# A change to a kernel

A Trainium2 kernel in Tile. Each change is traced through the code before it is run; then its result is given, and at the end why.

## The inputs

From the reference program:

~~~python
D_MODEL = 1024
BATCH = 1
SEQ = 1024
DEPTH = 1
DEC_BATCH = 1
DEC_SEQ = 32
PAST_LEN = 128
CHUNK = 64
N_PAST_CHUNKS = 8
ATT_HEADS = 8
ATT_HEAD_DIM = 64
ATT_WIDTH = ATT_HEADS * ATT_HEAD_DIM
MAX_REL = 256
REL_SIZE = MAX_REL + CHUNK
M_HEADS = 4
M_HEAD_DIM = 128
M_WIDTH = M_HEADS * M_HEAD_DIM
CONV_W = 4
D_FF = -(-8 * D_MODEL // (3 * 256)) * 256
IN_WIDTH = 3 * ATT_WIDTH + 4 * M_WIDTH + 2 * M_HEADS + 2 * D_MODEL
EPS = 1e-6
NEG = -1e30
kernel_name = 'hybrid_stream_bandattn_mlstm_step'
_drawn_inputs = setup_inputs
def setup_inputs(seed: int = 0) -> dict:
    key = jax.random.key(seed)
    ks = jax.random.split(key, 32)
    f32 = jnp.float32
    D = D_MODEL
    def nrm(k, shape, scale):
        return jax.random.normal(k, shape, f32) * scale
    pc = min(N_PAST_CHUNKS * CHUNK, PAST_LEN)
    b_if = jnp.concatenate([
        nrm(ks[14], (DEPTH, M_HEADS), 0.1),
        jnp.linspace(3.0, 6.0, M_HEADS, dtype=f32)[None, :] + nrm(ks[15], (DEPTH, M_HEADS), 0.1),
    ], axis=-1)
    return {
        'x_prompt': nrm(ks[0], (BATCH, SEQ, D), 1.0),
        'x_sample': nrm(ks[1], (DEC_BATCH, DEC_SEQ, D), 1.0),
        'cache_k': nrm(ks[2], (DEPTH, DEC_BATCH, pc, ATT_HEADS, ATT_HEAD_DIM), 1.0),
        'cache_v': nrm(ks[3], (DEPTH, DEC_BATCH, pc, ATT_HEADS, ATT_HEAD_DIM), 1.0),
        'state_conv': nrm(ks[4], (DEPTH, DEC_BATCH, CONV_W - 1, 2 * M_WIDTH), 1.0),
        'state_C': nrm(ks[5], (DEPTH, DEC_BATCH, M_HEADS, M_HEAD_DIM, M_HEAD_DIM), 1.0),
        'state_n': nrm(ks[6], (DEPTH, DEC_BATCH, M_HEADS, M_HEAD_DIM), 1.0),
        'state_m': nrm(ks[7], (DEPTH, DEC_BATCH, M_HEADS), 1.0),
        'c_prompt': nrm(ks[8], (BATCH, D), 1.0),
        'c_sample': nrm(ks[9], (DEC_BATCH, D), 1.0),
        'w_ada': nrm(ks[10], (DEPTH, D, 6 * D), 0.5 * D ** -0.5),
        'b_ada': nrm(ks[11], (DEPTH, 6 * D), 0.02),
        'g_mix': 1.0 + nrm(ks[12], (DEPTH, D), 0.02),
        'w_in': nrm(ks[13], (DEPTH, D, IN_WIDTH), D ** -0.5),
        'b_if': b_if,
        'conv_w': nrm(ks[16], (DEPTH, CONV_W, 2 * M_WIDTH), CONV_W ** -0.5),
        'conv_b': nrm(ks[17], (DEPTH, 2 * M_WIDTH), 0.02),
        'rel_bias': nrm(ks[18], (DEPTH, ATT_HEADS, REL_SIZE), 0.5),
        'mh_gain': 1.0 + nrm(ks[19], (DEPTH, M_WIDTH), 0.02),
        'w_br_att': nrm(ks[20], (DEPTH, ATT_WIDTH, D), ATT_WIDTH ** -0.5),
        'w_br_mlstm': nrm(ks[21], (DEPTH, M_WIDTH, D), M_WIDTH ** -0.5),
        'w_out': nrm(ks[22], (DEPTH, D, D), D ** -0.5),
        'g_ffn': 1.0 + nrm(ks[23], (DEPTH, D), 0.02),
        'w_gate_up': nrm(ks[24], (DEPTH, D, 2 * D_FF), D ** -0.5),
        'w_down': nrm(ks[25], (DEPTH, D_FF, D), D_FF ** -0.5),
        'g_final': 1.0 + nrm(ks[26], (D,), 0.02),
    }
def setup_inputs(seed=0):
    import zlib
    import numpy as np
    out = dict(_drawn_inputs(seed))
    spreads = {}
    factors = {'cache_k': 3.1, 'rel_bias': 4.908, 'mh_gain': 28.668, 'g_ffn': 8.0, 'g_final': 7.47}
    for name, (base, spread) in spreads.items():
        noise = np.random.default_rng([zlib.crc32(name.encode()), seed]).standard_normal(out[name].shape)
        drawn = base * np.exp(spread * noise) if base else spread * noise
        out[name] = jnp.asarray(drawn.astype(out[name].dtype))
    for name, factor in factors.items():
        out[name] = (out[name] * factor).astype(out[name].dtype)
    return out
~~~

## The kernel

This version passes the check below. Parts that the changes do not touch are left out, as marked.

~~~python
from contextlib import ExitStack
import concourse.bass as bass
import concourse.tile as tile
from concourse import mybir
from concourse.masks import make_identity
from concourse._compat import with_exitstack
F32 = mybir.dt.float32
F32R = mybir.dt.float32r
BF16 = mybir.dt.bfloat16
AF = mybir.ActivationFunctionType
ALU = mybir.AluOpType
ENG = mybir.EngineType
PSUM = bass.MemoryType.PSUM
DRAM = bass.MemoryType.DRAM
P = 128
D = 1024
S = 1024
TS = 32
T = S + TS
NT = 352
TILES = [(0, NT), (NT, 2 * NT), (2 * NT, 3 * NT)]
KD = D // P
H = 8
DH = 64
MH = 4
DFF = 2816
NF = DFF // P
EPS = 1e-6
BIG = 1e30
WIN = 640
FLEN = 767
NB = 9
NC = NB * MH
QA, KA, VA, QM, KM, VM, OM, GT, GA, GM = 0, 512, 1024, 1536, 2048, 2560, 3072, 3584, 3592, 4616
R_ADA, R_GMIX, R_GFFN, R_GAIN, R_CW, R_CB, R_C = 0, 48, 56, 64, 68, 100, 108
PASSES = ((0, 0), (1, 0), (0, 1))
def col_segments(lo, hi):
    out = []
    if lo < S:
        out.append((0, lo, min(hi, S)))
    if hi > S:
        out.append((1, max(lo, S), hi))
    return out
class Weights:
    def __init__(self):
        self.blocks = []
        self.loaded = self.split_n = self.done = 0
    def add(self, block):
        self.blocks.append(block)
    def advance(self):
        blocks = self.blocks
        n = len(blocks)
        while self.done < n and blocks[self.done][2] == 0:
            self.done += 1
        while True:
            if self.split_n < min(n, self.done + 2) and self.split_n < self.loaded:
                x = blocks[self.split_n]
                x[3] = x[1](x[3])
                self.split_n += 1
            elif self.loaded < min(n, self.split_n + 3):
                x = blocks[self.loaded]
                x[3] = x[0]()
                self.loaded += 1
            else:
                return
    def use(self, w):
        self.advance()
        assert any(w is x for x in self.blocks[self.done:self.split_n])
        return w[3]
    def used(self, w):
        w[2] -= 1
class Side:
    def __init__(self):
        self.jobs = []
        self.later = []
    def start(self, gen, steps, ticks, delay=0):
        job = [gen, steps / ticks, -delay * steps / ticks]
        self.jobs.append(job)
        return job
    def step(self, job):
        try:
            next(job[0])
            return True
        except StopIteration:
            self.jobs.remove(job)
            return False
    def tick(self):
        for job in list(self.jobs):
            job[2] += job[1]
            while job[2] >= 1.0 and job in self.jobs:
                job[2] -= 1.0
                self.step(job)
    def drain(self, job):
        while job in self.jobs:
            self.step(job)
    def flush(self):
        todo, self.later = self.later, []
        for fn in todo:
            fn()
@with_exitstack
def hybrid_stream_step(
# ... lines 102 to 104 left out
    c_prompt, c_sample, w_ada, b_ada, g_mix, w_in, b_if, conv_w, conv_b, rel_row,
    mh_gain, w_br_att, w_br_mlstm, w_out, g_ffn, w_gate_up, w_down, g_final,
    y_prompt, y_sample, new_k_p, new_v_p, new_conv_p, new_C_p, new_n_p, new_m_p,
    new_k_s, new_v_s, new_conv_s, new_C_s, new_n_s, new_m_s,
    dbg=None,
):
    nc = tc.nc
    dbg = dbg or {}
    pe, act, dve, pool, sp = nc.tensor, nc.scalar, nc.vector, nc.gpsimd, nc.sync
    xp, xs_in = x_prompt[0], x_sample[0]
    w_in, w_ada, w_out, w_down = w_in[0], w_ada[0], w_out[0], w_down[0]
    w_bra, w_brm, w_gu = w_br_att[0], w_br_mlstm[0], w_gate_up[0]
    cp = ctx.enter_context(tc.tile_pool(name="const", bufs=1))
    slots = ctx.enter_context(tc.tile_pool(name="slots", bufs=16))
    wraw = ctx.enter_context(tc.tile_pool(name="wraw", bufs=3))
    wsp = ctx.enter_context(tc.tile_pool(name="wsp", bufs=2))
    tmp = ctx.enter_context(tc.tile_pool(name="tmp", bufs=4))
    dr = ctx.enter_context(tc.tile_pool(name="scratch", bufs=1, space=DRAM))
    mm = ctx.enter_context(tc.tile_pool(name="mm", bufs=3, space=PSUM))
    ps = ctx.enter_context(tc.tile_pool(name="ps", bufs=1, space=PSUM))
# ... lines 125 to 127 left out
    def nm(s):
        uid[0] += 1
        return f"{s}_{uid[0]}"
    def slot(shape, dt=F32):
        return slots.tile(shape, dt, tag="s", name=nm("s"))
    def tmpt(shape=(P, T), dt=F32):
        return tmp.tile(list(shape), dt, tag="t", name=nm("t"))
    def mmt():
        return mm.tile([P, 512], F32, tag="mm", name=nm("mm"))
    def ps_s():
        return ps.tile([P, 1024], F32, tag="S", name=nm("psS"))
    def ps_t():
        return ps.tile([P, 1024], F32, tag="PT", name=nm("psT"))
    def ps_v():
        return ps.tile([P, 512], F32, tag="pv", name=nm("psV"))
    def f(ap):
        return ap.bitcast(F32)
    side = Side()
    W = Weights()
    ident = cp.tile([P, P], F32, name="ident")
    make_identity(nc, ident)
    ones = cp.tile([P, 2], F32, name="ones")
    pool.memset(ones, 1.0)
    mhalf = cp.tile([P, 16], F32, name="mhalf")
    pool.memset(mhalf, -0.5)
    prow = tmpt((P, P))
    sp.dma_start(prow[R_C:R_C + 8], c_prompt.rearrange("o (r c) -> (o r) c", c=P))
    sp.dma_start(prow[R_C + 8:R_C + 16], c_sample.rearrange("o (r c) -> (o r) c", c=P))
    xtok = []
    for i in range(KD):
        if i % 2 == 0:
            xt = slot([P, 2, D])
            xtok += [xt[:, 0], xt[:, 1]]
        sp.dma_start(xtok[i], xp[i * P:(i + 1) * P])
    xsm = slot([TS, D])
    sp.dma_start(xsm, xs_in)
    sp.dma_start(prow[R_ADA:R_ADA + 48], b_ada.rearrange("o (r c) -> (o r) c", c=P))
# ... lines 165 to 169 left out
    NR = R_C + 16
    cols = cp.tile([P, NR], F32, name="cols")
    csil = cp.tile([P, 2, KD], F32, name="csil")
    def param_cols():
        pt = ps_v()
        pe.transpose(pt[:, :NR], prow[:NR], ident[:NR, :NR])
        dve.tensor_copy(cols, pt[:, :NR])
        act.activation(csil, cols[:, R_C:R_C + 16].rearrange("p (c k) -> p c k", c=2), AF.Silu)
    def bc2(ap):
        return ap.unsqueeze(1).to_broadcast([P, 2, KD])
    def bcast_cols(dst, col, widths, base):
        at, i = base, 0
        while i < len(widths):
            pt = mmt()
            o, start = 0, at
            while i < len(widths) and o + widths[i] <= 512:
                n = widths[i]
                pe.matmul(pt[:, o:o + n], col[:n, i:i + 1].to_broadcast([n, P]), ident[:n, :n],
                          start=True, stop=True)
                o += n
                i += 1
            act.activation(dst[:, start:start + o], pt[:, :o], AF.Copy)
            at += o
    ssq = cp.tile([P, NB], F32, name="ssq")
    pool.memset(ssq, 1.0)
    rstd = cp.tile([P, NB], F32, name="rstd")
    xres = dr.tile([KD, P, T], F32, name="xres")
    xTs, xns = [], []
    for j in range(KD):
        if j % 2 == 0:
            xT2 = slot([P, 2, T])
        xTs.append(xT2[:, j % 2])
    was = []
    for k in range(KD - 1):
        wa = slot([P, 2048])
        sp.dma_start(wa, w_ada[k * P:(k + 1) * P, 0:2048])
        was.append(wa)
    def square_sum(i):
        n = P if i < 8 else TS
        src = xtok[i] if i < 8 else xsm
        junk = tmpt((P, D), BF16)
        dve.tensor_tensor_reduce(junk[:n], src, src, 1.0, 0.0, ALU.mult, ALU.add, ssq[:n, i:i + 1])
    def x_transposes(g, j):
        pt = mmt()
        for i in range(4):
            pe.transpose(pt[:, i * P:(i + 1) * P], xtok[g * 4 + i][:, j * P:(j + 1) * P], ident)
        act.activation(xTs[j][:, g * 512:(g + 1) * 512], pt, AF.Copy)
    for g in range(2):
        for i in range(4):
# ... lines 219 to 222 left out
    for j0 in range(0, KD, 4):
        pt = mmt()
        for j in range(j0, j0 + 4):
            pe.transpose(pt[:, (j - j0) * TS:(j - j0 + 1) * TS], xsm[:, j * P:(j + 1) * P], ident[:TS, :TS])
        for j in range(j0, j0 + 4):
            act.activation(xTs[j][:, S:T], pt[:, (j - j0) * TS:(j - j0 + 1) * TS], AF.Copy)
    wa = slot([P, 2048])
    sp.dma_start(wa, w_ada[(KD - 1) * P:, 0:2048])
    was.append(wa)
    param_cols()
    pool.tensor_scalar(ssq, ssq, 1.0 / D, EPS, op0=ALU.mult, op1=ALU.add)
    pool.tensor_tensor(rstd, ssq, mhalf[:, :NB], op=ALU.pow)
    RB = tmpt()
    def normalised(j):
        if j % 2 == 0:
            xn2 = slot([P, 2, T])
            xns.extend([xn2[:, 0], xn2[:, 1]])
        dve.tensor_tensor(xns[j], xTs[j], RB, op=ALU.mult)
# ... lines 241 to 249 left out
    sh1 = cp.tile([P, 2, KD], F32, name="sh1")
    s1 = cp.tile([P, 2, KD], F32, name="s1")
    def first_mod():
        arow = slot([2, 2048])
        act.activation(arow[:, :1024], psA[0][:2], AF.Copy)
        dve.tensor_copy(arow[:, 1024:], psA[1][:2])
        pt = ps_v()
        for b in range(16):
            pe.transpose(pt[:, 2 * b:2 * b + 2], arow[:, b * P:(b + 1) * P], ident[:2, :2])
        p3 = pt[:, :32].rearrange("p (b c) -> p c b", c=2)
        dve.tensor_tensor(sh1, p3[:, :, 0:8], bc2(cols[:, R_ADA:R_ADA + 8]), op=ALU.add)
        dve.tensor_tensor(s1, p3[:, :, 8:16], bc2(cols[:, R_ADA + 8:R_ADA + 16]), op=ALU.add)
        dve.tensor_scalar(s1, s1, 1.0, None, op0=ALU.add)
        dve.tensor_tensor(s1, s1, bc2(cols[:, R_GMIX:R_GMIX + 8]), op=ALU.mult)
    hs = []
    def first_h(j):
        h = slot([P, 2, T], F32R)
        hp = tmpt()
        for c, a, b in col_segments(0, T):
            act.activation(h[:, 0, a:b], xns[j][:, a:b], AF.Identity, bias=sh1[:, c, j:j + 1],
                           scale=s1[:, c, j:j + 1])
            pool.tensor_scalar(hp[:, a:b], xns[j][:, a:b], s1[:, c, j:j + 1], sh1[:, c, j:j + 1],
                               op0=ALU.mult, op1=ALU.add)
        dve.tensor_tensor(h[:, 1], hp, f(h[:, 0]), op=ALU.subtract)
        hs.append(h)
    def weight(parts, nk, uses=3, cuts=1):
        def load():
            raw = wraw.tile([P, KD, P], F32, tag="wraw", name=nm("wraw"))
            k = 0
            for src in parts:
                n = src.shape[0] // P
                sp.dma_start(raw[:, k:k + n], src.rearrange("(k p) c -> p k c", p=P))
                k += n
            return raw
        def split(raw):
            wt = wsp.tile([P, 2, KD, P], F32R, tag="wsp", name=nm("wsp"))
            for c in range(cuts):
                ks = slice(c * nk // cuts, (c + 1) * nk // cuts)
                act.activation(wt[:, 0, ks], raw[:, ks], AF.Copy)
                eng = pool if cuts > 1 else dve
                eng.tensor_tensor(wt[:, 1, ks], raw[:, ks], f(wt[:, 0, ks]), op=ALU.subtract)
            return wt
        return [load, split, uses, None]
    def unit(w, w0, xt, lo, hi, last=True):
        wt = W.use(w)
        pt = mmt()
        n = len(xt)
        for k in range(n):
            for q, (a, b) in enumerate(PASSES):
                pe.matmul(pt[:, :hi - lo], wt[:, a, w0 + k], xt[k][:, b, lo:hi],
                          start=(k == 0 and q == 0), stop=(k == n - 1 and q == 2))
            if k == n // 2:
                side.flush()
            if k % 2 == 1:
                side.tick()
        if last:
            W.used(w)
        return pt[:, :hi - lo]
    def first_units(w):
        wt = W.use(w)
        pts = [mmt() for _ in TILES]
        for k in range(KD):
            first_h(k)
            for pt, (lo, hi) in zip(pts, TILES):
                for q, (a, b) in enumerate(PASSES):
                    pe.matmul(pt[:, :hi - lo], wt[:, a, k], hs[k][:, b, lo:hi],
                              start=(k == 0 and q == 0), stop=(k == KD - 1 and q == 2))
        for _ in TILES:
            W.used(w)
        return [pt[:, :hi - lo] for pt, (lo, hi) in zip(pts, TILES)]
    def split_to(dst, src, lo, hi):
        act.activation(dst[:, 0, lo:hi], src, AF.Copy)
        dve.tensor_tensor(dst[:, 1, lo:hi], src, f(dst[:, 0, lo:hi]), op=ALU.subtract)
    gp_cm = tc.tile_pool(name="gates", bufs=1)
    gp = gp_cm.__enter__()
    att_cm = tc.tile_pool(name="att", bufs=2)
    ap_ = att_cm.__enter__()
    ya_d = dr.tile([4, P, T], F32, name="ya_d")
    rb_d = dr.tile([H, P, FLEN], F32, name="rb_d")
    g_d = dr.tile([16, P, T], F32, name="g_d")
    m_d = dr.tile([NC, P], F32, name="m_d")
    def w_cols(c0):
        return weight([w_in[:, c0:c0 + P]], KD)
    plan = []
    att_q, att_k, att_v, vst_t, kf_t, vf_t = {}, {}, {}, {}, {}, {}
    def k_block(hp):
        w = w_cols(KA + hp * P)
        def run():
            kt = att_k[hp] = slot([P, 2, T], F32R)
            kf = ap_.tile([P, T - 512], F32, tag="kf", name=nm("kf"), bufs=1)
            first = first_units(w) if hp == 0 else None
            for t, (lo, hi) in enumerate(TILES):
                pt = first[t] if hp == 0 else unit(w, 0, hs, lo, hi)
                split_to(kt, pt, lo, hi)
                a = max(lo, 512)
                if a < hi:
                    act.activation(kf[:, a - 512:hi - 512], pt[:, a - lo:], AF.Copy)
            W.advance()
            side.later.append(lambda: k_tail(hp, kf))
        run.w = w
        return run
    def k_tail(hp, kf):
        pt = mmt()
        for i in range(4):
            pe.transpose(pt[:, i * P:(i + 1) * P], kf[:, i * P:(i + 1) * P], ident)
        put_tokens(pt, new_k_p, hp)
        pt = mmt()
        pe.transpose(pt[:TS, :P], kf[:, 512:], ident)
        stg = ap_.tile([P, 4, P], F32, tag="stg", name=nm("stg"), bufs=2)
        dve.tensor_copy(stg[:TS, 0], pt[:TS, :P])
        sp.dma_start(new_k_s[0, 0].rearrange("t h d -> t (h d)")[:, hp * P:(hp + 1) * P], stg[:TS, 0])
    def put_tokens(pt, out, hp):
        stg = ap_.tile([P, 4, P], F32, tag="stg", name=nm("stg"), bufs=2)
        act.activation(stg, pt.rearrange("p (i c) -> p i c", i=4), AF.Copy)
        sp.dma_start(out[0, 0].rearrange("(i p) h d -> p i (h d)", p=P)[:, :, hp * P:(hp + 1) * P], stg)
    def v_block(hp):
        w = w_cols(VA + hp * P)
        def run():
            vf = tmpt()
            for lo, hi in TILES:
                pt = unit(w, 0, hs, lo, hi)
                act.activation(vf[:, lo:hi], pt, AF.Copy)
            W.advance()
            side.later.append(lambda: v_tail(hp, vf))
        run.w = w
        return run
    def v_tail(hp, vf):
        vt = att_v[hp] = slot([P, 2, KD, P], F32R)
        vst = vst_t[hp] = ap_.tile([TS, 2, P], F32R, tag="vst", name=nm("vst"))
        for g in range(2):
# ... lines 380 to 387 left out
        pt = mmt()
        pe.transpose(pt[:TS, :P], vf[:, S:T], ident)
        stg = ap_.tile([P, 4, P], F32, tag="stg", name=nm("stg"), bufs=2)
        dve.tensor_copy(stg[:TS, 0], pt[:TS, :P])
        sp.dma_start(new_v_s[0, 0].rearrange("t h d -> t (h d)")[:, hp * P:(hp + 1) * P], stg[:TS, 0])
        dve.tensor_copy(vst[:, 0], stg[:TS, 0])
        dve.tensor_tensor(vst[:, 1], stg[:TS, 0], f(vst[:, 0]), op=ALU.subtract)
    def q_block(hp):
        w = w_cols(QA + hp * P)
        def run():
            qt = att_q[hp] = slot([P, 2, T], F32R)
            if hp == 0:
                ckv = cache_loads()
            for lo, hi in TILES:
                pt = unit(w, 0, hs, lo, hi)
                act.activation(qt[:, 0, lo:hi], pt, AF.Copy, scale=DH ** -0.5)
                dve.scalar_tensor_tensor(qt[:, 1, lo:hi], pt, DH ** -0.5, f(qt[:, 0, lo:hi]),
                                         op0=ALU.mult, op1=ALU.subtract)
            if hp == 0:
                side.later.append(lambda: cache_kv(ckv))
        run.w = w
        return run
    def gate_block(g, j):
        w = w_cols((GA, GM)[g] + j * P)
        def run():
            raw = tmpt()
            for lo, hi in TILES:
                pt = unit(w, 0, hs, lo, hi)
                act.activation(raw[:, lo:hi], pt, AF.Copy)
            sp.dma_start(g_d[2 * j + g], raw)
        run.w = w
        return run
    ckv_t = []
    def cache_loads():
        ckv = tmpt((P, 2, 512))
        sp.dma_start(ckv[:, 0], cache_k[0, 0].rearrange("t h d -> t (h d)"))
        sp.dma_start(ckv[:, 1], cache_v[0, 0].rearrange("t h d -> t (h d)"))
        sp.dma_start(rb_d, bass.AP(rel_row.tensor, rel_row.offset, [[FLEN, H], [0, P], [1, FLEN]]))
        return ckv
    def cache_kv(ckv):
        t = slot([P, 2, 2, 512], F32R)
        cv, ck = t[:, 0], t[:, 1].rearrange("p s (g t) -> p s g t", g=4)
        pt = mmt()
        for g in range(4):
            pe.transpose(pt[:, g * P:(g + 1) * P], ckv[:, 0, g * P:(g + 1) * P], ident)
        pt4 = pt.rearrange("p (g t) -> p g t", g=4)
        act.activation(ck[:, 0], pt4, AF.Copy)
        dve.tensor_tensor(ck[:, 1], pt4, f(ck[:, 0]), op=ALU.subtract)
        dve.tensor_copy(cv[:, 0], ckv[:, 1])
        dve.tensor_tensor(cv[:, 1], ckv[:, 1], f(cv[:, 0]), op=ALU.subtract)
        ckv_t.extend([ck, cv])
    def rel_bias_tile(h):
        bt = ap_.tile([P, WIN], F32, tag="bias", name=nm("bias"))
        base = rb_d[h]
        sp.dma_start(bt, bass.AP(base.tensor, base.offset + 127, [[FLEN - 1, P], [1, WIN]]))
        pool.memset(bt[0:64, 576:640], -BIG)
        pool.memset(bt[64:128, 0:64], -BIG)
        return bt
    def attention(hp):
# ... lines 447 to 451 left out
        def scores(it):
# ... lines 453 to 458 left out
            st = ap_.tile([P, WIN], F32, tag="st", name=nm("st"), bufs=3)
            mx = ap_.tile([P, 4], F32, tag="mx", name=nm("mx"), bufs=4)
# ... lines 461 to 485 left out
        def normalise(st, mx, n, w):
            dve.reciprocal(mx[:n, 3:4], mx[:n, 2:3])
            pool.tensor_scalar(st[:n, :w], st[:n, :w], mx[:n, 3:4], 1.0, op0=ALU.mult, op1=ALU.mult)
        def transposed(st, n, w):
            pT = ps_t()
            pv = ap_.tile([P, 2, WIN], F32R, tag="pT", name=nm("pT"))
# ... lines 492 to 501 left out
            return pT, pv, cuts
        def low_part(pT, pv, cuts):
            for m, a, b in cuts:
                dve.tensor_tensor(pv[:m, 1, a:b], pT[:m, a:b], f(pv[:m, 0, a:b]), op=ALU.subtract)
# ... lines 506 to 548 left out
    ATT_STEPS = 21
    GT9 = gp.tile([P, NB, 8], F32, name="gates9")
    bif = gp.tile([P, 8], F32, name="bif")
    scol = gp.tile([P, 24], F32, name="scol")
    vms = gp.tile([TS, 2, 2, P + 1], F32, name="vms")
    gw = gp.tile([P, 6, NC], F32, name="gw")
    gt = gp.tile([NC, 7, P], F32, name="gt")
    mrow = gp.tile([1, 4, NC], F32, name="mrow")
    mcol = gp.tile([NC, 2], F32, name="mcol")
    wc = gp.tile([P, 4, NC], F32, name="wc")
    ncv = gp.tile([P, 6, KD], F32, name="ncv")
    tri = gp.tile([P, P], F32, name="tri")
    maskbig = gp.tile([P, P], F32, name="maskbig")
# ... lines 562 to 575 left out
        pt = mmt()
# ... lines 577 to 579 left out
    def vm_block(pr):
        wd = 256 + (8 if pr == 0 else 0)
        def load():
            raw = slot([P, KD, 264])
            sp.dma_start(raw[:, :, :256],
                         w_in[:, VM + pr * 256:VM + (pr + 1) * 256].rearrange("(k p) c -> p k c", p=P))
            if pr == 0:
                sp.dma_start(raw[:, :, 256:264], w_in[:, GT:GT + 8].rearrange("(k p) c -> p k c", p=P))
            return raw
        def split(raw):
            wh, wl = slot([P, KD, 264], F32R), slot([P, KD, 264], F32R)
            act.activation(wh[:, :, :wd], raw[:, :, :wd], AF.Copy)
            dve.tensor_tensor(wl[:, :, :wd], raw[:, :, :wd], f(wh[:, :, :wd]), op=ALU.subtract)
            return wh, wl
# ... lines 594 to 620 left out
    def gcol(i):
        return gw[:, i].rearrange("p (b h) -> p b h", b=NB)
# ... lines 623 to 649 left out
        pt = mmt()
# ... lines 651 to 658 left out
        pt = mmt()
# ... lines 660 to 667 left out
        pt = mmt()
# ... lines 669 to 688 left out
        pt = mmt()
# ... lines 690 to 695 left out
        act.activation(WI, M, AF.Exp, bias=mcol[:, 0:1], scale=-1.0)
# ... lines 697 to 701 left out
        act.activation(WS, cT, AF.Exp, bias=mcol[:, 1:2])
# ... lines 703 to 705 left out
        pt = mmt()
# ... lines 707 to 731 left out
        cuts = ((dst[:, 0:S], 0, S), (dst[:, S:T], S + 3, TS))
# ... lines 733 to 747 left out
    def mlstm(pr):
        mp = mp_t[0]
        h0 = 2 * pr
        for job in conv_jobs + gate_jobs:
            side.drain(job)
        C = mp.tile([P, 2, P + 1], F32, tag="C", name=nm("C"), bufs=3)
# ... lines 754 to 757 left out
        def state_out(C, oc, on):
            for hh in range(2):
                sp.dma_start(oc[0, 0, h0 + hh], C[:, hh, :P])
                sp.dma_start(on[0, 0, h0 + hh:h0 + hh + 1].rearrange("o d -> d o"), C[:, hh, P:P + 1])
        def first(i):
            n = P if i < 8 else TS
            t0 = i * P
            mb = mp.tile([P, 2, P], F32, tag="mb", name=nm("mb"), bufs=3)
# ... lines 766 to 773 left out
            Wt = mp.tile([P, 2, P], F32, tag="W", name=nm("W"), bufs=3)
# ... lines 775 to 779 left out
            kw = mp.tile([P, 2, P], F32, tag="kw", name=nm("kw"))
# ... lines 781 to 785 left out
        def weigh(pa, Wt, n):
            sv = pa[:n, :256].rearrange("p (h t) -> p h t", h=2)[:, :, :n]
            dve.scalar_tensor_tensor(Wt[:n, :, :n], sv, P ** -0.5, Wt[:n, :, :n], op0=ALU.mult, op1=ALU.mult)
        def second(i, Wt, kw, n, t0):
            if i == 8:
                state_out(st["C"], new_C_p, new_n_p)
                C = st["C"] = mp.tile([P, 2, P + 1], F32, tag="C", name=nm("C"), bufs=3)
# ... lines 793 to 795 left out
            C = st["C"]
# ... lines 797 to 806 left out
            num = mp.tile([P, 2, P + 1], F32, tag="num", name=nm("num"), bufs=4)
# ... lines 808 to 811 left out
            Cn = mp.tile([P, 2, P + 1], F32, tag="C", name=nm("C"), bufs=3)
# ... lines 813 to 818 left out
            dn = mp.tile([P, 4, 2], F32, tag="dn", name=nm("dn"), bufs=3)
# ... lines 820 to 823 left out
            sq = mp.tile([P, P], F32, tag="sq", name=nm("sq"))
# ... lines 825 to 830 left out
        def scaled(num, dn, n):
            for hh in range(2):
                dve.tensor_scalar(num[:n, hh, :P], num[:n, hh, :P], dn[:n, 1, hh:hh + 1], dn[:n, 3, hh:hh + 1],
                                  op0=ALU.mult, op1=ALU.mult)
        def third(num, n, t0):
            pt = ps_v()
            for hh in range(2):
                pe.transpose(pt[:, hh * P:hh * P + n], num[:n, hh, :P], ident[:n, :n])
            for hh in range(2):
                act.activation(hT[:, hh, t0:t0 + n], pt[:, hh * P:hh * P + n], AF.Copy,
                               scale=cols[:, R_GAIN + h0 + hh:R_GAIN + h0 + hh + 1])
        a, b, c = {}, {}, {}
        for i in range(NB + 3):
# ... lines 844 to 854 left out
            if 0 <= i - 1 < NB:
                _, Wt, kw, n, t0 = a.pop(i - 1)
                b[i - 1] = second(i - 1, Wt, kw, n, t0) + (n, t0)
            yield
        state_out(st["C"], new_C_s, new_n_s)
    ML_STEPS = 2 * (NB + 3)
    amod2 = cp.tile([P, 4, 2, KD], F32, name="amod2")
    gt1, sh2, s2, gt2 = (amod2[:, i] for i in range(4))
    def ada_rest():
        for ch in range(8):
            ac = tmpt((P, 2, 512))
            for k in range(KD):
                wa = gp.tile([P, 512], F32, tag="wa", name=nm("wa"), bufs=2)
                sp.dma_start(wa, w_ada[k * P:(k + 1) * P, 2 * D + ch * 512:2 * D + (ch + 1) * 512])
                for c in range(2):
                    if k == 0:
                        dve.tensor_scalar(ac[:, c], wa, csil[:, c, 0:1], None, op0=ALU.mult)
                    else:
                        dve.scalar_tensor_tensor(ac[:, c], wa, csil[:, c, k:k + 1], ac[:, c],
                                                 op0=ALU.mult, op1=ALU.add)
                    yield
            pt = mmt()
            for c in range(2):
                for j in range(4):
                    o = c * 4 + j
                    pe.matmul(pt[:, o:o + 1], ac[:, c, j * P:(j + 1) * P], ones[:, 0:1], start=True, stop=True)
            r0 = R_ADA + 2 * KD + ch * 4
            dve.tensor_tensor(amod2[:, ch // 2, :, (ch % 2) * 4:(ch % 2 + 1) * 4],
                              pt[:, :8].rearrange("p (c k) -> p c k", c=2),
                              cols[:, r0:r0 + 4].unsqueeze(1).to_broadcast([P, 2, 4]), op=ALU.add)
            yield
        dve.tensor_scalar(s2, s2, 1.0, None, op0=ALU.add)
        dve.tensor_tensor(s2, s2, bc2(cols[:, R_GFFN:R_GFFN + KD]), op=ALU.mult)
    ADA_STEPS = 136
    om = [None, None]
    ym, ya = [], []
    def om_block(b):
        w = w_cols(OM + b * P)
        def run():
            if b % 2 == 0:
                om[b // 2] = slot([P, 2, T])
            for lo, hi in TILES:
                pt = unit(w, 0, hs, lo, hi)
                act.activation(om[b // 2][:, b % 2, lo:hi], pt, AF.Copy)
        run.w = w
        return run
    def branch_operands():
        for b in range(4):
            o = om[b // 2][:, b % 2]
            act.activation(o, o, AF.Sigmoid)
            dve.tensor_tensor(o, o, hm_n[b // 2][:, b % 2], op=ALU.mult)
            y = slot([P, 2, T], F32R)
            yield
            split_to(y, o, 0, T)
            ym.append(y)
            yield
        if "ym" in dbg:
            for h in range(MH):
                sp.dma_start(dbg["ym"][h], om[h // 2][:, h % 2])
        for b in range(4):
            raw = tmpt()
            sp.dma_start(raw, ya_d[b])
            y = slot([P, 2, T], F32R)
            split_to(y, raw, 0, T)
            ya.append(y)
            yield
    BR_STEPS = 12
    def chain(*gens):
        for g in gens:
            yield from g
    def b_qkv(hp):
        return [k_block(hp), v_block(hp), q_block(hp)]
    gates = [(g, j) for j in range(KD) for g in range(2)]
    def b_gates(a, b):
        return [gate_block(g, j) for g, j in gates[a:b]]
    def mix(a, b):
        out = []
        for i, x in enumerate(a):
            out.append(x)
            out += b[i * len(b) // len(a):(i + 1) * len(b) // len(a)]
        return out
    def open_mls():
        att_cm.__exit__(None, None, None)
        mls_cm = tc.tile_pool(name="mls", bufs=2)
        mp_t.append(mls_cm.__enter__())
        mp_t.append(mls_cm)
    def conv_rows():
        yield
        pt = mmt()
        pe.transpose(pt[:48, :P], ncv, ident)
        ncr = tmpt((48, P))
        dve.tensor_copy(ncr, pt[:48, :P])
        sp.dma_start(new_conv_p[0, 0].rearrange("j (r c) -> (j r) c", c=P), ncr[0:24])
        sp.dma_start(new_conv_s[0, 0].rearrange("j (r c) -> (j r) c", c=P), ncr[24:48])
    nothing = lambda: None
    segs = [
        (nothing, b_qkv(0), None, 0),
        (nothing, mix(b_qkv(1), b_gates(0, 2)), lambda: attention(0), ATT_STEPS),
        (nothing, mix(b_qkv(2), b_gates(2, 4)), lambda: attention(1), ATT_STEPS),
# ... lines 954 to 956 left out
        (open_mls, [vm_block(1), conv_block(2), conv_block(6), conv_block(3), conv_block(7)],
         lambda: mlstm(0), ML_STEPS),
        (nothing, [om_block(b) for b in range(4)] + b_gates(6, 16),
         lambda: chain(mlstm(1), conv_rows(), branch_operands()), ML_STEPS + BR_STEPS + 3),
    ]
    for _, blocks, _, _ in segs:
        for run in blocks:
            W.add(run.w)
    w_merge = [weight([w_bra[:, j * P:(j + 1) * P], w_brm[:, j * P:(j + 1) * P]], KD) for j in range(KD)]
    parts = [TILES[:2], TILES[2:]]
    w_o = [[weight([w_out[:, j * P:(j + 1) * P]], KD, len(p), 3 - len(p)) for j in range(KD)] for p in parts]
    groups = [range(0, 6), range(6, 12), range(12, 17), range(17, 22)]
    w_f, w_d = {}, {}
    for gi, grp in enumerate(groups):
        for fb in grp:
            w_f[fb] = (weight([w_gu[:, fb * P:(fb + 1) * P]], KD),
                       weight([w_gu[:, DFF + fb * P:DFF + (fb + 1) * P]], KD))
        for pi, p in enumerate(parts if gi == len(groups) - 1 else [TILES]):
            for j in range(KD):
                w_d[gi, pi, j] = weight([w_down[grp[0] * P:(grp[-1] + 1) * P, j * P:(j + 1) * P]], len(grp), len(p))
    for w in w_merge + w_o[0] + w_o[1]:
        W.add(w)
    for gi, grp in enumerate(groups):
        for fb in grp:
            W.add(w_f[fb][0])
            W.add(w_f[fb][1])
        for pi in range(2 if gi == len(groups) - 1 else 1):
            for j in range(KD):
                W.add(w_d[gi, pi, j])
    W.advance()
    first_mod()
    for j in range(KD):
        sp.dma_start(xres[j], xTs[j])
    for i, (before, blocks, gen, steps) in enumerate(segs):
        before()
        job = None
        if i == 1:
            ada = side.start(ada_rest(), ADA_STEPS, 400)
        if gen is not None:
            ticks = sum(4 * run.w[2] for run in blocks)
            delay = 13 if i >= 5 else 0
            job = side.start(gen(), steps, ticks - delay - 4, delay)
        for run in blocks:
            run()
        if job:
            side.drain(job)
    side.drain(ada)
    side.flush()
    mp_t[1].__exit__(None, None, None)
    gp_cm.__exit__(None, None, None)
    x2p = ctx.enter_context(tc.tile_pool(name="x2p", bufs=1))
    x2 = [x2p.tile([P, T], F32, name=f"x2_{j}") for j in range(KD)]
    merged = []
    for j in range(KD):
        ga, gm = tmpt(), tmpt()
        sp.dma_start(ga, g_d[2 * j])
        sp.dma_start(gm, g_d[2 * j + 1])
        sp.dma_start(x2[j], xres[j])
        mg = slot([P, 2, T], F32R)
        for lo, hi in TILES:
            act.activation(gm[:, lo:hi], gm[:, lo:hi], AF.Sigmoid)
            act.activation(ga[:, lo:hi], ga[:, lo:hi], AF.Sigmoid)
            pm = unit(w_merge[j], 4, ym, lo, hi, False)
            dve.tensor_tensor(gm[:, lo:hi], pm, gm[:, lo:hi], op=ALU.mult)
            pa = unit(w_merge[j], 0, ya, lo, hi)
            dve.tensor_tensor(ga[:, lo:hi], pa, ga[:, lo:hi], op=ALU.mult)
            dve.tensor_tensor(ga[:, lo:hi], ga[:, lo:hi], gm[:, lo:hi], op=ALU.add)
            split_to(mg, ga[:, lo:hi], lo, hi)
        merged.append(mg)
    ss, rb2 = tmpt(), tmpt()
    h2 = []
    def modulate(j, lo, hi):
        hp = x2p.tile([P, NT], F32, tag="sl", name=nm("hp"), bufs=4)
        for c, a, b in col_segments(lo, hi):
            hv = hp[:, a - lo:b - lo]
            dve.scalar_tensor_tensor(hv, x2[j][:, a:b], s2[:, c, j:j + 1], rb2[:, a:b], op0=ALU.mult, op1=ALU.mult)
            act.activation(h2[j][:, 0, a:b], hv, AF.Identity, bias=sh2[:, c, j:j + 1])
            dve.scalar_tensor_tensor(h2[j][:, 1, a:b], hv, sh2[:, c, j:j + 1], f(h2[j][:, 0, a:b]),
                                     op0=ALU.add, op1=ALU.subtract)
    def second_norm(tiles):
        a0, a1 = tiles[0][0], tiles[-1][1]
        subs = [(a, min(a + P, a1)) for a in range(a0, a1, P)]
        pt = ps_v()
        rs = x2p.tile([P, 2, 8], F32, tag="rs", name=nm("rs"), bufs=2)
        dve.memset(rs[:, 0], 1.0)
        for i, (a, b) in enumerate(subs):
            pe.matmul(pt[:b - a, i:i + 1], ss[:, a:b], ones[:, 0:1], start=True, stop=True)
            dve.tensor_scalar(rs[:b - a, 0, i:i + 1], pt[:b - a, i:i + 1], 1.0 / D, EPS, op0=ALU.mult, op1=ALU.add)
        pool.tensor_tensor(rs[:, 1], rs[:, 0], mhalf[:, :8], op=ALU.pow)
        yield
        bcast_cols(rb2, rs[:, 1], [b - a for a, b in subs], a0)
        yield
        for j in range(KD):
            if len(h2) <= j:
                h2.append(slot([P, 2, T], F32R))
            for lo, hi in tiles:
                modulate(j, lo, hi)
                yield
    for pi, tiles in enumerate(parts):
        if pi == 1:
            job = side.start(second_norm(parts[0]), 18, 24)
        for j in range(KD):
            for lo, hi in tiles:
                pt = unit(w_o[pi][j], 0, merged, lo, hi)
                for c, a, b in col_segments(lo, hi):
                    dve.scalar_tensor_tensor(x2[j][:, a:b], pt[:, a - lo:b - lo], gt1[:, c, j:j + 1], x2[j][:, a:b],
                                             op0=ALU.mult, op1=ALU.add)
                if j == 0:
                    act.activation(ss[:, lo:hi], x2[j][:, lo:hi], AF.Square)
                else:
                    sq = x2p.tile([P, NT], F32, tag="sl", name=nm("sq2"), bufs=4)
                    act.activation(sq, x2[j][:, lo:hi], AF.Square)
                    pool.tensor_tensor(ss[:, lo:hi], ss[:, lo:hi], sq, op=ALU.add)
        if pi == 1:
            side.drain(job)
    if "x2" in dbg:
        for j in range(KD):
            sp.dma_start(dbg["x2"][j], x2[j])
    gB = tmpt((P, D))
    sp.dma_start(gB, bass.AP(g_final.tensor, g_final.offset, [[0, P], [1, D]]))
    def finish(a, b):
        n = b - a
        py = ps_s() if (a // P) % 2 == 0 else ps_t()
        for j in range(KD):
            pe.transpose(py[:n, j * P:(j + 1) * P], x2[j][:, a:b], ident)
        st = x2p.tile([P, 2], F32, tag="fst", name=nm("fst"), bufs=2)
        y = tmpt((P, D))
        act.activation(y[:n], py[:n], AF.Square, accum_out=st[:n, 0:1])
        pool.tensor_scalar(st[:n, 0:1], st[:n, 0:1], 1.0 / D, EPS, op0=ALU.mult, op1=ALU.add)
        pool.tensor_tensor(st[:n, 1:2], st[:n, 0:1], mhalf[:n, 0:1], op=ALU.pow)
        dve.scalar_tensor_tensor(y[:n], py[:n], st[:n, 1:2], gB[:n], op0=ALU.mult, op1=ALU.mult)
        sp.dma_start(y_prompt[0, a:b] if a < S else y_sample[0], y[:n])
    def finish_some(ranges):
        for a, b in ranges:
            finish(a, b)
            yield
    def gate_unit(fb, t):
        lo, hi = t
        pg = unit(w_f[fb][0], 0, h2, lo, hi)
        sl = x2p.tile([P, NT], F32, tag="sl", name=nm("sl"), bufs=4)
        act.activation(sl, pg, AF.Silu)
        return sl
    def up_unit(fb, t, sl, at):
        lo, hi = t
        pu = unit(w_f[fb][1], 0, h2, lo, hi)
        dve.tensor_tensor(sl, pu, sl, op=ALU.mult)
        split_to(at, sl, lo, hi)
    for gi, grp in enumerate(groups):
        acts = []
        for fb in grp:
            at = slot([P, 2, T], F32R)
            if fb == 0:
                job = side.start(second_norm(parts[1]), 10, 14)
                sl = [gate_unit(fb, t) for t in TILES[:2]]
                for t, x in zip(TILES[:2], sl):
                    up_unit(fb, t, x, at)
                side.drain(job)
                up_unit(fb, TILES[2], gate_unit(fb, TILES[2]), at)
            else:
                sl = [gate_unit(fb, t) for t in TILES]
                for t, x in zip(TILES, sl):
                    up_unit(fb, t, x, at)
            acts.append(at)
        last = gi == len(groups) - 1
        for pi, part in enumerate(parts if last else [TILES]):
            if pi == 1:
                job = side.start(finish_some([(i * P, (i + 1) * P) for i in range(5)]), 5, 20)
            for j in range(KD):
                for lo, hi in part:
                    pt = unit(w_d[gi, pi, j], 0, acts, lo, hi)
                    for c, a, b in col_segments(lo, hi):
                        dve.scalar_tensor_tensor(x2[j][:, a:b], pt[:, a - lo:b - lo], gt2[:, c, j:j + 1],
                                                 x2[j][:, a:b], op0=ALU.mult, op1=ALU.add)
            if pi == 1:
                side.drain(job)
    for _ in finish_some([(i * P, (i + 1) * P) for i in range(5, 8)] + [(S, T)]):
        pass
_INS = ["x_prompt", "x_sample", "cache_k", "cache_v", "state_conv", "state_C", "state_n", "state_m",
        "c_prompt", "c_sample", "w_ada", "b_ada", "g_mix", "w_in", "b_if", "conv_w", "conv_b", "rel_bias",
        "mh_gain", "w_br_att", "w_br_mlstm", "w_out", "g_ffn", "w_gate_up", "w_down", "g_final"]
_KV = (1, 1, 512, H, DH)
_OUTS = [(1, S, D), (1, TS, D), _KV, _KV, (1, 1, 3, D), (1, 1, MH, P, P), (1, 1, MH, P), (1, 1, MH),
         (1, 1, TS, H, DH), (1, 1, TS, H, DH), (1, 1, 3, D), (1, 1, MH, P, P), (1, 1, MH, P), (1, 1, MH)]
def kernel(**inputs):
    import numpy as _np
# ... lines 1142 to 1144 left out
    from concourse.bass_utils import run_bass_kernel_spmd as _run
    nc = _bacc.Bacc("TRN2", target_bir_lowering=False, num_devices=1, dynamic_dma_scratch_size=1024)
    arrays, args = {}, []
    for name in _INS:
# ... lines 1149 to 1153 left out
        args.append(nc.dram_tensor(f"in_{name}_dram", a.shape, _mybir.dt.from_np(a.dtype), kind="ExternalInput").ap())
    for i, shape in enumerate(_OUTS):
        args.append(nc.dram_tensor(f"out_{i}_dram", shape, F32, kind="ExternalOutput").ap())
    with _tile.TileContext(nc) as tc:
        hybrid_stream_step(tc, *args)
    r = _run(nc, [arrays], core_ids=[0])
    return tuple(r.results[0][f"out_{i}_dram"] for i in range(len(_OUTS)))
~~~

## The check

Each version is built for the chip and then run in the instruction-level simulator with its race detector on. The run must end, and the outputs must be finite and agree with the reference within bounds. A version can fail by a data race, a semaphore race, a deadlock, NaN or inf, wrong values, a read of memory that it has not written, or a refusal by the build. The simulator fills memory that was never written with NaN and refuses most reads of bytes that still belong to an earlier tile. Tile gives a tile its slot at its first write; tiles of one tag take their slots in the order in which the code first writes them, while other ready work may be reordered; a deadlock over slots is found when the kernel is built. The race detector takes semaphore waits and drains, with what follows from them, as order. Queue order serves between TensorE's matmuls and transposes, except in the row-tile case below; on another engine it does not order a compute instruction's write after an earlier compute instruction's read, whatever the distance. It also counts as data races, when nothing orders them, two engines on one PSUM bank and 32-partition quadrant, reads included; two matmuls from different row tiles of one tiling mode into one bank and quadrant; and two Pool instructions in which different Q7 cores both read or both write the same 16 partitions, the cores being counted from each operand's start partition. A wait on an engine's compute instruction covers its earlier compute instructions. Most reads of SBUF or PSUM bytes last written under another tensor's name are refused, padding included.

## Change 1, to the kernel above

~~~diff
--- before.py
+++ after.py
@@ -45,6 +45,7 @@
     def __init__(self):
         self.blocks = []
         self.loaded = self.split_n = self.done = 0
+        self.ahead = 2
     def add(self, block):
         self.blocks.append(block)
     def advance(self):
@@ -53,7 +54,7 @@
         while self.done < n and blocks[self.done][2] == 0:
             self.done += 1
         while True:
-            if self.split_n < min(n, self.done + 2) and self.split_n < self.loaded:
+            if self.split_n < min(n, self.done + self.ahead) and self.split_n < self.loaded:
                 x = blocks[self.split_n]
                 x[3] = x[1](x[3])
                 self.split_n += 1
@@ -272,7 +273,7 @@
                                op0=ALU.mult, op1=ALU.add)
         dve.tensor_tensor(h[:, 1], hp, f(h[:, 0]), op=ALU.subtract)
         hs.append(h)
-    def weight(parts, nk, uses=3, cuts=1):
+    def weight(parts, nk, uses=3, home=None):
         def load():
             raw = wraw.tile([P, KD, P], F32, tag="wraw", name=nm("wraw"))
             k = 0
@@ -282,12 +283,9 @@
                 k += n
             return raw
         def split(raw):
-            wt = wsp.tile([P, 2, KD, P], F32R, tag="wsp", name=nm("wsp"))
-            for c in range(cuts):
-                ks = slice(c * nk // cuts, (c + 1) * nk // cuts)
-                act.activation(wt[:, 0, ks], raw[:, ks], AF.Copy)
-                eng = pool if cuts > 1 else dve
-                eng.tensor_tensor(wt[:, 1, ks], raw[:, ks], f(wt[:, 0, ks]), op=ALU.subtract)
+            wt = slot([P, 2, KD, P], F32R) if home is slots else wsp.tile([P, 2, KD, P], F32R, tag="wsp", name=nm("wsp"))
+            act.activation(wt[:, 0, :nk], raw[:, :nk], AF.Copy)
+            dve.tensor_tensor(wt[:, 1, :nk], raw[:, :nk], f(wt[:, 0, :nk]), op=ALU.subtract)
             return wt
         return [load, split, uses, None]
     def unit(w, w0, xt, lo, hi, last=True):
@@ -963,15 +961,17 @@
         for run in blocks:
             W.add(run.w)
     w_merge = [weight([w_bra[:, j * P:(j + 1) * P], w_brm[:, j * P:(j + 1) * P]], KD) for j in range(KD)]
-    parts = [TILES[:2], TILES[2:]]
-    w_o = [[weight([w_out[:, j * P:(j + 1) * P]], KD, len(p), 3 - len(p)) for j in range(KD)] for p in parts]
+    parts = [TILES[:1], TILES[1:]]
+    parts_d = [[(0, 396), (396, 792)], [(792, T)]]
+    w_o = [[weight([w_out[:, j * P:(j + 1) * P]], KD, len(p)) for j in range(KD)] for p in parts]
     groups = [range(0, 6), range(6, 12), range(12, 17), range(17, 22)]
     w_f, w_d = {}, {}
     for gi, grp in enumerate(groups):
         for fb in grp:
-            w_f[fb] = (weight([w_gu[:, fb * P:(fb + 1) * P]], KD),
-                       weight([w_gu[:, DFF + fb * P:DFF + (fb + 1) * P]], KD))
-        for pi, p in enumerate(parts if gi == len(groups) - 1 else [TILES]):
+            pool_ = slots if fb == 1 else wsp
+            w_f[fb] = (weight([w_gu[:, fb * P:(fb + 1) * P]], KD, 3, pool_),
+                       weight([w_gu[:, DFF + fb * P:DFF + (fb + 1) * P]], KD, 3, pool_))
+        for pi, p in enumerate(parts_d if gi == len(groups) - 1 else [TILES]):
             for j in range(KD):
                 w_d[gi, pi, j] = weight([w_down[grp[0] * P:(grp[-1] + 1) * P, j * P:(j + 1) * P]], len(grp), len(p))
     for w in w_merge + w_o[0] + w_o[1]:
@@ -1024,37 +1024,50 @@
             split_to(mg, ga[:, lo:hi], lo, hi)
         merged.append(mg)
     ss, rb2 = tmpt(), tmpt()
+    sq_last = {}
     h2 = []
-    def modulate(j, lo, hi):
-        hp = x2p.tile([P, NT], F32, tag="sl", name=nm("hp"), bufs=4)
-        for c, a, b in col_segments(lo, hi):
-            hv = hp[:, a - lo:b - lo]
-            dve.scalar_tensor_tensor(hv, x2[j][:, a:b], s2[:, c, j:j + 1], rb2[:, a:b], op0=ALU.mult, op1=ALU.mult)
-            act.activation(h2[j][:, 0, a:b], hv, AF.Identity, bias=sh2[:, c, j:j + 1])
-            dve.scalar_tensor_tensor(h2[j][:, 1, a:b], hv, sh2[:, c, j:j + 1], f(h2[j][:, 0, a:b]),
-                                     op0=ALU.add, op1=ALU.subtract)
     def second_norm(tiles):
         a0, a1 = tiles[0][0], tiles[-1][1]
-        subs = [(a, min(a + P, a1)) for a in range(a0, a1, P)]
+        subs = [(a, min(a + P, hi)) for lo, hi in tiles for a in range(lo, hi, P)]
         pt = ps_v()
         rs = x2p.tile([P, 2, 8], F32, tag="rs", name=nm("rs"), bufs=2)
         dve.memset(rs[:, 0], 1.0)
         for i, (a, b) in enumerate(subs):
-            pe.matmul(pt[:b - a, i:i + 1], ss[:, a:b], ones[:, 0:1], start=True, stop=True)
-            dve.tensor_scalar(rs[:b - a, 0, i:i + 1], pt[:b - a, i:i + 1], 1.0 / D, EPS, op0=ALU.mult, op1=ALU.add)
+            lo = a - a % NT
+            sq = sq_last[lo]
+            pe.matmul(pt[:b - a, i:i + 1], ss[:, a:b], ones[:, 0:1], start=True, stop=False)
+            pe.matmul(pt[:b - a, i:i + 1], sq[:, a - lo:b - lo], ones[:, 0:1], start=False, stop=True)
+        for n in sorted({b - a for a, b in subs}):
+            for i, (a, b) in enumerate(subs):
+                if b - a == n:
+                    dve.tensor_scalar(rs[:n, 0, i:i + 1], pt[:n, i:i + 1], 1.0 / D, EPS, op0=ALU.mult, op1=ALU.add)
         pool.tensor_tensor(rs[:, 1], rs[:, 0], mhalf[:, :8], op=ALU.pow)
         yield
         bcast_cols(rb2, rs[:, 1], [b - a for a, b in subs], a0)
         yield
-        for j in range(KD):
-            if len(h2) <= j:
-                h2.append(slot([P, 2, T], F32R))
-            for lo, hi in tiles:
-                modulate(j, lo, hi)
+        todo = []
+        for lo, hi in tiles:
+            for j in range(KD):
+                if len(h2) <= j:
+                    h2.append(slot([P, 2, T], F32R))
+                hp = x2p.tile([P, NT], F32, tag="sl", name=nm("hp"), bufs=5)
+                for c, a, b in col_segments(lo, hi):
+                    hv = hp[:, a - lo:b - lo]
+                    dve.scalar_tensor_tensor(hv, x2[j][:, a:b], s2[:, c, j:j + 1], rb2[:, a:b],
+                                             op0=ALU.mult, op1=ALU.mult)
+                    act.activation(h2[j][:, 0, a:b], hv, AF.Identity, bias=sh2[:, c, j:j + 1])
+                if todo:
+                    low(*todo.pop())
+                todo.append((hp, j, lo, hi))
                 yield
+        low(*todo.pop())
+    def low(hp, j, lo, hi):
+        for c, a, b in col_segments(lo, hi):
+            dve.scalar_tensor_tensor(h2[j][:, 1, a:b], hp[:, a - lo:b - lo], sh2[:, c, j:j + 1],
+                                     f(h2[j][:, 0, a:b]), op0=ALU.add, op1=ALU.subtract)
     for pi, tiles in enumerate(parts):
         if pi == 1:
-            job = side.start(second_norm(parts[0]), 18, 24)
+            job = side.start(second_norm(parts[0]), 11, 40)
         for j in range(KD):
             for lo, hi in tiles:
                 pt = unit(w_o[pi][j], 0, merged, lo, hi)
@@ -1064,9 +1077,12 @@
                 if j == 0:
                     act.activation(ss[:, lo:hi], x2[j][:, lo:hi], AF.Square)
                 else:
-                    sq = x2p.tile([P, NT], F32, tag="sl", name=nm("sq2"), bufs=4)
+                    sq = x2p.tile([P, NT], F32, tag="sl", name=nm("sq2"), bufs=5)
                     act.activation(sq, x2[j][:, lo:hi], AF.Square)
-                    pool.tensor_tensor(ss[:, lo:hi], ss[:, lo:hi], sq, op=ALU.add)
+                    if j < KD - 1:
+                        pool.tensor_tensor(ss[:, lo:hi], ss[:, lo:hi], sq, op=ALU.add)
+                    else:
+                        sq_last[lo] = sq
         if pi == 1:
             side.drain(job)
     if "x2" in dbg:
@@ -1093,7 +1109,7 @@
     def gate_unit(fb, t):
         lo, hi = t
         pg = unit(w_f[fb][0], 0, h2, lo, hi)
-        sl = x2p.tile([P, NT], F32, tag="sl", name=nm("sl"), bufs=4)
+        sl = x2p.tile([P, NT], F32, tag="sl", name=nm("sl"), bufs=5)
         act.activation(sl, pg, AF.Silu)
         return sl
     def up_unit(fb, t, sl, at):
@@ -1103,24 +1119,26 @@
         split_to(at, sl, lo, hi)
     for gi, grp in enumerate(groups):
         acts = []
-        for fb in grp:
+        if gi == 0:
+            job = side.start(second_norm(parts[1]), 19, 30)
+            W.ahead = 4
+            acts = [slot([P, 2, T], F32R) for _ in range(2)]
+            for t in TILES:
+                for fb in range(2):
+                    up_unit(fb, t, gate_unit(fb, t), acts[fb])
+                if t is TILES[1]:
+                    side.drain(job)
+            W.ahead = 2
+        for fb in grp[len(acts):]:
             at = slot([P, 2, T], F32R)
-            if fb == 0:
-                job = side.start(second_norm(parts[1]), 10, 14)
-                sl = [gate_unit(fb, t) for t in TILES[:2]]
-                for t, x in zip(TILES[:2], sl):
-                    up_unit(fb, t, x, at)
-                side.drain(job)
-                up_unit(fb, TILES[2], gate_unit(fb, TILES[2]), at)
-            else:
-                sl = [gate_unit(fb, t) for t in TILES]
-                for t, x in zip(TILES, sl):
-                    up_unit(fb, t, x, at)
+            sl = [gate_unit(fb, t) for t in TILES]
+            for t, x in zip(TILES, sl):
+                up_unit(fb, t, x, at)
             acts.append(at)
         last = gi == len(groups) - 1
-        for pi, part in enumerate(parts if last else [TILES]):
+        for pi, part in enumerate(parts_d if last else [TILES]):
             if pi == 1:
-                job = side.start(finish_some([(i * P, (i + 1) * P) for i in range(5)]), 5, 20)
+                job = side.start(finish_some([(i * P, (i + 1) * P) for i in range(6)]), 6, 20)
             for j in range(KD):
                 for lo, hi in part:
                     pt = unit(w_d[gi, pi, j], 0, acts, lo, hi)
@@ -1129,7 +1147,7 @@
                                                  x2[j][:, a:b], op0=ALU.mult, op1=ALU.add)
             if pi == 1:
                 side.drain(job)
-    for _ in finish_some([(i * P, (i + 1) * P) for i in range(5, 8)] + [(S, T)]):
+    for _ in finish_some([(i * P, (i + 1) * P) for i in range(6, 8)] + [(S, T)]):
         pass
 _INS = ["x_prompt", "x_sample", "cache_k", "cache_v", "state_conv", "state_C", "state_n", "state_m",
         "c_prompt", "c_sample", "w_ada", "b_ada", "g_mix", "w_in", "b_if", "conv_w", "conv_b", "rel_bias",
~~~

### Trace

1. Hunks, in order.
 - `Weights` gains `self.ahead = 2`, which `advance` uses as its split bound. It touches tags `wsp`, `wraw` and, later, `s`.
 - `weight` loses `cuts` and gains `home`. The split goes to `slot(...)` or `wsp`, always with ACT and DVE.
 - `parts` becomes 1+2 tiles; `parts_d` is new, with widths 396, 396 and 264. The weights of `fb == 1` live in `slots`.
 - `second_norm` sums `ss` and a kept `sq_last[lo]` through an accumulating matmul pair in `ps_v`. It walks tile by tile, and `low` runs one step late.
 - `w_o` loop: job rate 11/40, tag `sl` has bufs=5, and the add of j=7 is dropped.
 - Group 0: units for `fb` 0 and 1 alternate per tile, under `W.ahead = 4` and a job at 19/30.
 - `finish_some` covers 6 blocks under the last down part, and 6..8 plus the sample afterwards.

2. Space. `sl` grows by 352*4 = 1408 B.
 - slots 16*8448 = 135168, wraw 3*4096 = 12288, wsp 2*8192 = 16384, tmp 4*4224 = 16896 on the printed lines. The sum is 180736.
 - x2 is 8*4224 = 33792 and `sl` is 7040; `rs` and `fst` take 144 before padding. The running total is 221712.
 - Printed constants: 512+8+64+496+64+36+36+64+64+256 = 1600, giving 223312 B.
 - The limit is 229376 less the kernel's 1024 B of DMA scratch, 228352. About 5040 B remain for padding and unseen tiles. The gates and mls pools are closed by then. It fits on the printed lines.
 - A weight in a slot takes 2*8*128*4 = 8192 B, within 8448.

3. `w_o` and `W`. Part 0 weights have 1 use, part 1 weights 2. Every `w_o` unit ends in `W.used`, so the counts reach zero exactly. The removed `cuts` path held Pool's share of the split. DVE reading fp32 SBUF and writing `wt[:, 1, :nk]` is legal, and matmuls read only k < nk (5 or 6 in the down weights).

4. `sq_last`. Do all bytes exist at the read?
 - The subs of part 0 are (0,128), (128,256), (256,352). `a - a % NT` gives 0 for each.
 - Part 1 gives 352, 480, 608 → 352 and 704, 832, 960 → 704. Slices end at 352, the width that `act.activation(sq, ...)` fills.
 - `ss` holds j = 0..6 and `sq` holds j = 7, so the sum stays that of 8 squares.
 - Part 0's tile is read in the job's first step, at tick 4 of part 1 (4*0.275 = 1.1), after `sq_last[0] = sq`. Part 1's two tiles are read at tick 2 of group 0. With 5 `sl` buffers neither is overtaken.

5. Accumulation bits. Column i gets `start=True, stop=False`, then `start=False` on the same column and the same 128 or 96 partitions. The next column's start clears bits over the bank and written quadrants, as the Trainium skill's PSUM page states, but only after column i is complete. Both are TensorE writes to one tile with full K, so queue order keeps the pair together. DVE then reads `pt[:n, i:i+1]` with n the partitions written, and Tile orders the bank between PE and DVE. Rows 96..127 of the short columns keep the 1.0 of `dve.memset(rs[:, 0], 1.0)`, so `pow` meets no NaN.

6. `bcast_cols` for part 1: widths 128, 128, 96, 128, 128, 96. The first chunk takes 480 columns, the next width making 608 > 512; it writes rb2[352:832]. The second takes 224 and writes rb2[832:1056]. Together they are exactly the part, each within one 512-column bank.

7. Does any group 0 matmul read `h2` before it is written in program order? Tile would then see no producer.
 - Job 2 has 19 steps: norm, broadcast, 16 highs, end. Each 8-block unit ticks 4 times.
 - Tile 0 has four units, 16 ticks, 16*19/30 = 10.13, so 10 steps. That covers the highs j = 0..7 of (352,704), but lows only j = 0..6.
 - `gate_unit(0, TILES[1])` ticks at k=1 (10.77) and k=3 (11.4). Step 11 emits the high of j=0 at 704, then `low(*todo.pop())` for j=7 at 352. The matmul reading `xt[7][:, 1, 352:704]` is at k=7, later in the code.
 - Tile 2: the drain at `if t is TILES[1]` precedes its first unit. Tile 0 was finished by the drain in the `w_o` loop.
 The margin is thin, but every write comes first.

8. `ahead = 4`. Number f00..f30 as 0..6.
 - The first use has done=0, and blocks 0..3 become split: 0 and 1 in `wsp`, 2 and 3 in slots. Slots hold 8 `h2`; the 8 `merged` had their last reads in `w_o[1][7]`. Adding 2 weights and 2 `acts` makes 12.
 - Through tiles 0 and 1 nothing reaches zero, and the assert range [0:4] contains each used block.
 - Tile 2: up(0) has done=1 and splits 4 into block 0's buffer. gate(1) has done=2 and splits 5 into block 1's. up(1) has done=3 and splits 6, also in `wsp`, while 4 and 5 hold both buffers with their reads still to come.

9. Is that third `wsp` tile a deadlock? Block 6's first write waits for the release of block 4, which needs the three `gate_unit(2, t)` calls. Those need block 4 (already split), `h2`, `mm` tiles and `sl` tiles; none needs block 6. Their PSUM evacuations by `act.activation(sl, pg, AF.Silu)` are ready work on ACT that may be placed before the delayed split, because scheduling occurs on leaving the context. No earlier-ordered first write of tags `mm`, `sl` or `s` sits behind block 6. In `wraw`, blocks 7 and 8 fit beside 6 and only 9 waits for it; blocks 4 and 5 have already left it. There is no cycle, only an early entry in the tag's order.

10. Afterwards `W.ahead = 2`: the use of block 4 has done=4 and split_n=7, the bound is 6, so nothing is split and [4:7] contains it. Later bounds catch up at done=5. Slots peak at 8 + 2 + 6 = 16 even if the two weights lingered. Live `sl`: at most two `hp` and one `sl` in the alternating part, three `sl` later, against 5.

11. PSUM in `mm`: a unit holds one bank while a side step takes up to two, each evacuated within that step. That makes three, and the evacuations depend on neither the unit's end nor a later tile.

12. Down projection. 396 and 264 columns fit a bank. `col_segments(792, 1056)` gives 792..1024 and 1024..1056, each using its own `gt2` column. The `w_d` keys pi=0,1 match the `W.add` loop, with uses 2 and 1. `finish` of blocks 0..5 reads x2 up to 768 ≤ 792, all final after pi=0. With 5 blocks a unit gives 2 ticks, so 16 ticks run 4 steps, and `side.drain(job)` issues the rest. Blocks 6, 7 and the sample follow the drain, alternating `ps_s` and `ps_t`.

13. `low` reads `hp` after ACT has written the high half. Its closure is defined before the first `side.start(second_norm...)`. Operands are fp32 SBUF with [P,1] scalars, all starting at partition 0.

14. Weighing. `ada_rest` and `branch_operands` are not altered. The riskiest access is the low half of `h2[7]` over (352,704), closed by step 11 falling at k=3 before the k=7 matmul. Next is the over-early split of f30, closed by the absence of any dependence of f20's readers on it. What remains is some doubt about how the builder handles that early `wsp` tile. The forecast is that the version passes.

Verdict before the run: it passes the check (chance of passing: 83 in 100).

### Result

The version deadlocked.

~~~text
DeadlockException: Deadlock detected!
Tile wsp_1336_10507 (needed by I-10508, InstActivation from kernel.py::287) is waiting for a slot of tag 'wsp' of pool 'wsp' (bufs=2); all of that tag's slots are held by wsp_1329_10442, wsp_1332_10475.
Tile wraw_1337_10510 (needed by I-10511, InstDMACopy from kernel.py::282) is waiting for a slot of tag 'wraw' of pool 'wraw' (bufs=3); all of that tag's slots are held by wraw_1294_10073, wraw_1330_10445, wraw_1333_10478.
Tile mm_1344_10595 (needed by I-10596, InstMatmult from kernel.py::297) is waiting for a slot of tag 'mm' of pool 'mm' (bufs=3); all of that tag's slots are held by mm_1338_10512, mm_1340_10541, mm_1342_10568.
If the tiles on a line above must be live at the same time, raise bufs= for their tag or give some of them another tag.
  line 1175, in kernel: with _tile.TileContext(nc) as tc:
~~~

## Trying a fix

The `wsp` line names block 6, the first weight of `fb` 3: its ACT copy waits while `wsp_1329` and `wsp_1332`, blocks 4 and 5, hold both buffers. `self.done + self.ahead` with 4 lets `up_unit(1, TILES[2])` issue that split at done=3, before any matmul reading block 4. The `mm` line shows `mm_1338`, that up unit, and `mm_1340`, `mm_1342`, two gate units of `fb` 2, unreleased; `mm_1344` is the third, whose matmuls block 4 also needs. Their readers are on ACT and DVE, likely kept behind the blocked split. `wraw_1337`, block 9, waits behind blocks 6, 7 and 8. Only blocks 2 and 3 justify the wider bound. One repair is to split them, then return to 2 before tile 2, so a `wsp` split follows all reads of its buffer's earlier weight.

~~~diff
--- before.py
+++ after.py
@@ -1123,4 +1123,6 @@
             job = side.start(second_norm(parts[1]), 19, 30)
             W.ahead = 4
+            W.advance()
+            W.ahead = 2
             acts = [slot([P, 2, T], F32R) for _ in range(2)]
             for t in TILES:
@@ -1129,5 +1131,4 @@
                 if t is TILES[1]:
                     side.drain(job)
-            W.ahead = 2
         for fb in grp[len(acts):]:
             at = slot([P, 2, T], F32R)
~~~

The explicit advance splits blocks 1 to 3, block 0 being split already. Afterwards block 4 is split at done=3, block 5 at done=4 and block 6 at done=5, each after the last matmul on the buffer it takes, so no split waits on later code. The assert still holds with [0:4], [3:5] and [4:6]. Space is unchanged, and slots peak at 16. The remaining risk is a later race or wrong value that the build failure hid. Chance of passing: 86 in 100.

The patched version passed the check.

The build now finishes and the whole check passes, though the patched version was not run on a chip. The run does not test the two edits apart, nor show directly which instruction held back ACT and DVE. The patch cures the deadlock and keeps the interleaved units and the two weights in `slots`. It adds some order: blocks 4 and 5 are split at done 3 and 4, where 1 and 2 left their buffers free.

## Why change 1 failed

A split into `wsp` is safe without further counting only where it is issued after the last read of the weight two `wsp` tiles back, because later work on ACT and DVE is not certain to overtake it. Issued earlier, it is safe only if that last read needs nothing that may be stuck behind it. The rule follows from bufs=2 and code order. Before the change `self.done + 2` ensured it: a block was split only once the block two before it had no uses left, and the weight two `wsp` tiles back is that block or an earlier one.

On a chip. The build stops while the instructions are being ordered, so no program exists and nothing reaches a chip.

The trace in hindsight. Step 9 went wrong. Step 8 had found the third `wsp` tile, but step 9 let the evacuations go first as "ready work on ACT that may be placed before the delayed split". It took a reordering for granted, and counted tags one by one.

Between the split and block 4's last read stand `up_unit(1, TILES[2], ...)` and three gate units. They need four `mm` tiles against bufs=3, so the last waits for an evacuation that follows the split in code order. Step 11 counted banks only for one unit and its side step, and step 14 repeated step 9's closure.

Step 8's arithmetic, step 9's `wraw` count and step 10's bound hold on recount.

To carry over. When a prefetch bound is raised over a tag with fixed bufs, find each moment when the new tile's first write is issued before the last read of the tile it replaces. Then count the other tags' tiles needed up to that read, and look at what writes its inputs, treating evacuations and input writes later on the same engines as possibly stuck behind the write.
